# A change to a kernel

A Trainium2 kernel in Tile. Each change is traced through the code before it is run; then its result is given, and at the end why.

## The inputs

From the reference program:

~~~python
D_MODEL = 1024
BATCH = 1
SEQ = 512
DEPTH = 2
N_A_LAYERS = DEPTH // 2
N_B_LAYERS = DEPTH - N_A_LAYERS
CONV_WIDTH = 31
HEAD_DIM = 64
N_HEADS = D_MODEL // HEAD_DIM
N_KV_HEADS = N_HEADS // 4
GROUP = N_HEADS // N_KV_HEADS
WINDOW = 128
BLOCK = 128
N_BUCKETS = 32
MAX_DISTANCE = 128
D_FF = -(-8 * D_MODEL // (3 * 256)) * 256
EPS = 1e-6
NEG_INF = -1e30
kernel_name = "yoco_conformer_swa_sink_hybrid"
_drawn_inputs = setup_inputs
def setup_inputs(seed: int = 0) -> dict:
    key = jax.random.key(seed)
    ks = jax.random.split(key, 24)
    f32 = jnp.float32
    D, HD, KVD = D_MODEL, N_HEADS * HEAD_DIM, N_KV_HEADS * HEAD_DIM
    nrm = lambda k, shape, scale: jax.random.normal(k, shape, f32) * scale
    gain = lambda k, shape: 1.0 + 0.05 * jax.random.normal(k, shape, f32)
    return {
        "x": jax.random.normal(ks[0], (BATCH, SEQ, D), f32),
        "norm_mix": gain(ks[1], (DEPTH, D)),
        "norm_ffn": gain(ks[2], (DEPTH, D)),
        "conv_w_pw1": nrm(ks[3], (N_A_LAYERS, D, 2 * D), D ** -0.5),
        "conv_b_pw1": nrm(ks[4], (N_A_LAYERS, 2 * D), 0.02),
        "conv_w_dw": nrm(ks[5], (N_A_LAYERS, CONV_WIDTH, D), CONV_WIDTH ** -0.5),
        "conv_b_dw": nrm(ks[6], (N_A_LAYERS, D), 0.02),
        "conv_ln_g": gain(ks[7], (N_A_LAYERS, D)),
        "conv_ln_b": nrm(ks[8], (N_A_LAYERS, D), 0.02),
        "conv_w_pw2": nrm(ks[9], (N_A_LAYERS, D, D), D ** -0.5),
        "conv_b_pw2": nrm(ks[10], (N_A_LAYERS, D), 0.02),
        "norm_kv": gain(ks[11], (D,)),
        "w_kv": nrm(ks[12], (D, 2 * KVD), D ** -0.5),
        "w_q": nrm(ks[13], (N_B_LAYERS, D, HD), D ** -0.5),
        "w_o": nrm(ks[14], (N_B_LAYERS, HD, D), HD ** -0.5),
        "sinks": nrm(ks[15], (N_B_LAYERS, N_HEADS), 0.5),
        "rel_bias": nrm(ks[16], (N_BUCKETS, N_HEADS), 0.5),
        "ffn_w_up": nrm(ks[17], (DEPTH, D, 2 * D_FF), D ** -0.5),
        "ffn_w_down": nrm(ks[18], (DEPTH, D_FF, D), D_FF ** -0.5),
        "norm_final": gain(ks[19], (D,)),
    }
def setup_inputs(seed=0):
    import zlib
    import numpy as np
    out = dict(_drawn_inputs(seed))
    spreads = {}
    factors = {'conv_b_pw1': 3.659, 'conv_ln_b': 4.162, 'norm_kv': 4.739, 'sinks': 8.0}
    for name, (base, spread) in spreads.items():
        noise = np.random.default_rng([zlib.crc32(name.encode()), seed]).standard_normal(out[name].shape)
        drawn = base * np.exp(spread * noise) if base else spread * noise
        out[name] = __import__('jax').numpy.asarray(drawn.astype(out[name].dtype))
    for name, factor in factors.items():
        out[name] = (out[name] * factor).astype(out[name].dtype)
    return out
~~~

## The kernel

This version passes the check below. Parts that the changes do not touch are left out, as marked.

~~~python
from contextlib import ExitStack, nullcontext
import numpy as np
import concourse.bass as bass
import concourse.tile as tile
from concourse import mybir
from concourse.masks import make_identity
from concourse._compat import with_exitstack
F32 = mybir.dt.float32
F32R = mybir.dt.float32r
AF = mybir.ActivationFunctionType
ALU = mybir.AluOpType
PSUM = bass.MemoryType.PSUM
DRAM = bass.MemoryType.DRAM
P = 128
D = 1024
S = 512
FF = 2816
KT = D // P
FT = FF // P
TAPS = 31
PAD = TAPS - 1
NH = 16
HD = 64
NBLK = S // P
BAND = 2 * P
NBUCKET = 32
EPS = 1e-6
# ... lines 28 to 37 stand in the diff
ROUND_COLS = [4 * sum(ROUNDS[:ct]) for ct in range(KT + 1)]
Q_HEADS = [g * 8 + s * 4 + j for g in range(2) for j in range(4) for s in range(2)]
HEAD_COLS = np.concatenate([np.arange(h * HD, (h + 1) * HD) for h in Q_HEADS])
PARAM_COLS = {}
_c = 0
for _n, _k in (("mix0", 8), ("mix1", 8), ("ffn0", 8), ("ffn1", 8), ("b1", 16), ("bdw", 8),
               ("lng", 8), ("lnb", 8), ("b2", 8), ("kv", 8), ("fin", 8)):
    PARAM_COLS[_n] = _c
    _c += _k
NPARAM = _c
def chunk_plan():
    plan = []
    def pw1():
        plan.extend(("pw1", ct, half) for ct in range(KT) for half in range(2))
    def pw2():
        for g in range(2):
            for kp in range(KT // 2):
                plan.append(("pw2", kp, g))
    def ups(layer, lo, hi):
        for pair in range(lo, hi):
            if pair >= PLAIN[layer]:
                plan.extend(("prod", layer, pair, j) for j in range(7))
                continue
            for half in range(2):
                for which in range(2):
# ... lines 63 to 70 stand in the diff
                plan.append(("down", layer, kp, g))
    pw1()
    pw2()
    for part in HALVES0:
        ffn(0, *part)
    for part in range(2):
        for half in range(2):
            plan.append(("kv", part, half))
    for quarter in range(4):
        for half in range(2):
            plan.append(("q", half, quarter))
    for part in range(2):
        for g in range(2):
            for kp in range(2):
                plan.append(("o", part * 2 + kp, g))
    for part in HALVES1:
        ffn(1, *part)
    ups(1, *LAST)
    for kp in range(*LAST):
        for g in range(2):
            plan.append(("down", 1, kp, g))
    return plan
PLAN = chunk_plan()
CHUNKS = [c for c in dict.fromkeys(PLAN) if "prod" not in c[0]]
CHUNKS += [("up", layer, pair, half, which) for layer in range(2) for pair in range(PLAIN[layer], FT // 2)
           for which in range(2) for half in range(2)]
CHUNKS += [("dn", layer, key, half, which) for _, layer, key, j in (c for c in PLAN if c[0] == "dprod") if j == 0
           for which in range(2) for half in range(2)]
CHUNK_AT = {c: i for i, c in enumerate(CHUNKS)}
def lay_weights(w):
    out = np.zeros((len(CHUNKS), P, 1024), np.float32)
    q = w["w_q"][0][:, HEAD_COLS]
    o = w["w_o"][0][HEAD_COLS, :]
    for i, c in enumerate(CHUNKS):
# ... lines 105 to 117 stand in the diff
        else:
            src = {"pw2": w["conv_w_pw2"][0], "o": o}.get(c[0])
            if src is None:
                src = w["ffn_w_down"][c[1]]
            kp, g = c[-2], c[-1]
            t = src[kp * 256:(kp + 1) * 256, g * 512:(g + 1) * 512].reshape(2, P, 512)
        out[i, :, 0:t.shape[0] * t.shape[2]] = t.transpose(1, 0, 2).reshape(P, -1)
    return out
def lay_rounds(w):
    taps = w["conv_w_dw"][0].reshape(TAPS, KT, 4, 32)
    t = np.empty((4, 32, ROUND_COLS[-1]), np.float32)
    for ct, r in enumerate(ROUNDS):
        j = TAPS - N_DIAG[ct] - 4 * r
        part = taps[j:j + 4 * r, ct].reshape(r, 4, 4, 32)
        t[:, :, ROUND_COLS[ct]:ROUND_COLS[ct + 1]] = part.transpose(1, 3, 2, 0).reshape(4, 32, 4 * r)
    return t.reshape(P, -1)
def lay_params(w):
    vecs = {
# ... lines 136 to 139 left out
        "b2": w["conv_b_pw2"][0], "kv": w["norm_kv"], "fin": w["norm_final"],
    }
    return np.concatenate([vecs[n].reshape(-1, P) for n in PARAM_COLS]).T.copy()
def band_onehot():
    dist = np.arange(128)
    half = NBUCKET // 2
# ... lines 146 to 155 left out
def hybrid_trunk(ctx: ExitStack, tc: tile.TileContext, xT, W, prm_in, wdw_in, rnd_in, sinks, relb, onehot, fin, out):
    nc = tc.nc
    cpool = ctx.enter_context(tc.tile_pool(name="const", bufs=1))
    quads = ctx.enter_context(tc.tile_pool(name="quads", bufs=11))
    wpool = ctx.enter_context(tc.tile_pool(name="wts", bufs=4))
    tmp = ctx.enter_context(tc.tile_pool(name="tmp", bufs=5))
    small = ctx.enter_context(tc.tile_pool(name="small", bufs=4))
    ps = ctx.enter_context(tc.tile_pool(name="ps", bufs=8, space=PSUM))
    dpool = ctx.enter_context(tc.tile_pool(name="dram", bufs=1, space=DRAM))
    ctr = [0]
    def uid(s):
        ctr[0] += 1
        return f"{s}{ctr[0]}"
    def bank():
        return ps.tile([P, 512], F32, tag="bank", name=uid("bank"))
    def quad(dt=F32R):
        return quads.tile([P, 4, 512], dt, tag="quad", name=uid("quad"))
    def temp():
        return tmp.tile([P, 512], F32, tag="tmp", name=uid("tmp"))
    def f32(ap):
        return ap.bitcast(F32)
# ... lines 177 to 183 stand in the diff
    def width(i):
        return N_DOWN * 256 if PLAN[i][0] == "dprod" else 1024
    def load_block(i):
        kind, layer, key, j = PLAN[i]
        if j == 0:
            four[kind, layer, key] = str_pool[0].tile([P, 3, 1024], F32, tag="blocks", name=uid("blocks"))
        if j < 2:
            w = width(i)
# ... lines 192 to 198 stand in the diff
            if j:
                nc.sync.dma_start(f[:, 2, 0:w], part(1, 1))
    def block(i):
# ... lines 202 to 208 stand in the diff
            return a12
        if j == 2:
# ... lines 211 to 231 stand in the diff
                stream["dma"] += 1
                continue
            if raw_until[-4] >= stream["split"]:
                return
            raw_until.append(i)
            r = wpool.tile([P, 1024], F32, tag="raw", name=uid("raw"), bufs=4)
            nc.sync.dma_start(r, W[CHUNK_AT[PLAN[i]]])
            raws[i] = r
            stream["dma"] += 1
# ... lines 241 to 247 stand in the diff
            split_chunk(i)
    def split_chunk(i):
        r = block(i) if "prod" in PLAN[i][0] else raws.pop(i)
        w = width(i)
        stream["split"] = i + 1
        hi = wpool.tile([P, 1024], F32R, tag="whi", name=uid("whi"))[:, 0:w]
        lo = wpool.tile([P, 1024], F32R, tag="wlo", name=uid("wlo"))[:, 0:w]
        with ExitStack() as hold:
            for ins in held[0]:
                hold.enter_context(tc.issue_after(ins))
            done = (nc.scalar.copy(hi, r).ins, lo_engine[0].tensor_sub(lo, r, f32(hi)).ins)
        splits[i] = (hi, lo)
        return done
    class Turn:
        last = None
        def __call__(self, op, *args, **kw):
            with tc.issue_after(self.last) if self.last is not None else nullcontext():
                self.last = op(*args, **kw).ins
    jobs, background, rate, seen = [], [], [0], [0]
    def job(gen, *points):
        jobs.append([gen, points, 0])
    def due_at(points, g):
        for (g0, n0), (g1, n1) in zip(points, points[1:]):
# ... lines 271 to 273 left out
    def pace():
        g = seen[0] = seen[0] + 1
        for j in list(jobs):
            while j[2] < due_at(j[1], g):
# ... lines 278 to 281 left out
    def tick(n):
        while n > 0 and background:
            if next(background[0], "end") == "end":
                background.pop(0)
            else:
                n -= 1
    def flush():
        for j in jobs:
            for _ in j[0]:
                pass
        jobs.clear()
        tick(1 << 30)
    due = [0.0]
    def get(*key):
        advance()
        pace()
        due[0] += rate[0]
        tick(int(due[0]))
        due[0] -= int(due[0])
        i = stream["use"]
        assert PLAN[i] == key, (PLAN[i], key)
        stream["use"] += 1
        hi, lo = splits.pop(i)
        n = {"pw1": 4, "kv": 4, "up": 4, "q": 4, "prod": 4, "dprod": N_DOWN}.get(key[0], 2)
        sh = dict(a=n)
        return tuple(w.rearrange("p (a b) -> p a b", **sh) for w in (hi, lo))
# ... lines 308 to 315 left out
    def mm3(out, w, x, start, stop, **kw):
        nc.tensor.matmul(out, w[0], x[0], start=start, stop=False, **kw)
        nc.tensor.matmul(out, w[0], x[1], start=False, stop=False, **kw)
        nc.tensor.matmul(out, w[1], x[0], start=False, stop=stop, **kw)
# ... lines 320 to 325 left out
    HALF = (slice(0, 256), slice(256, 512))
# ... lines 327 to 337 left out
    for i in range(2):
        early.append(tuple(wpool.tile([P, 1024], dt, tag=tag, name=uid(tag), **kw) for dt, tag, kw in
# ... lines 340 to 358 left out
    idle = bank()
    for _ in range(N_WARM):
# ... lines 361 to 369 left out
    def col(name, i):
        c = PARAM_COLS[name] + i
        return prm[:, c:c + 1]
    class Rms:
# ... lines 374 to 378 left out
        def add(self, t, eng=nc.gpsimd, own=False):
            sq = temp()
            if own:
                eng.tensor_mul(sq, t, t)
            else:
                nc.scalar.square(sq, t)
            if eng in self.acc:
                eng.tensor_add(sq, self.acc[eng], sq)
            self.acc[eng] = sq
        def step1(self):
# ... lines 389 to 392 left out
            parts = [(i, a) for a in self.acc.values() for i in range(NBLK)]
            for n, (i, a) in enumerate(parts):
                self.matmul(st[:, i:i + 1], a[:, i * P:(i + 1) * P], ones_c, start=n == 0, stop=n == len(parts) - 1)
            ms = small.tile([P, 4], F32, tag="ms", name=uid("ms"))
            self.had = nc.vector.tensor_scalar(ms, st[:, 0:4], 1.0 / D, EPS, op0=ALU.mult, op1=ALU.add).ins
            self.rs = small.tile([P, 4], F32, tag="rs", name=uid("rs"))
            nc.gpsimd.tensor_tensor(self.rs, ms, mhalf, op=ALU.pow)
# ... lines 400 to 411 left out
    def new_bc():
        return tmp.tile([P, 512], F32, tag="rsbc", name=uid("rsbc"), bufs=1)
    def split_scaled(dst, src, g):
        nc.scalar.mul(dst[0], src, g)
        nc.vector.scalar_tensor_tensor(dst[1], src, g, f32(dst[0]), op0=ALU.mult, op1=ALU.subtract)
    def split(dst, src):
        nc.scalar.copy(dst[0], src)
        nc.vector.tensor_sub(dst[1], src, f32(dst[0]))
    def cut(pair, tok):
        return pair[0][:, tok], pair[1][:, tok]
    def down_group(keys, act_of):
        banks = [bank() for _ in range(4)]
        last = len(keys) - 1
        for ci, (key, kts) in enumerate(keys):
            whi, wlo = get(*key)
            order = [(k, m) for k in range(2) for m in range(4)]
            if ci == last:
                order = [(k, m) for m in range(4) for k in range(2)]
            for k, m in order:
# ... lines 431 to 442 stand in the diff
                t = h[g * 4 + m]
                nc.vector.tensor_add(t, banks[m], t)
                if on_h is not None:
                    on_h(g * 4 + m)
    def halves(t):
        return t.rearrange("p (m s) -> p m s", m=2)
    class Rights:
        SLOT = (0, 1, 2, 4, 5, 3, 6)
        def __init__(self):
            self.hi, self.lo = [], []
        def add(self):
            for t in (self.hi, self.lo):
                if len(t) < N_DOWN - 1:
                    q = quads.tile([P, 8, 256], F32R, tag="quad", name=uid("quad"))
                else:
                    q = hid_pool[0].tile([P, 8, 256], F32R, tag="hid", name=uid("hid"))
                t.append(q)
        def put(self, slot, src):
            n = src.shape[1]
            split(tuple(t[-1][:, slot:slot + n, :] for t in (self.hi, self.lo)), src)
        def finish(self, b1, b2):
            self.add()
# ... lines 465 to 468 left out
            nc.vector.scalar_tensor_tensor(b2[:, 0], t[:, 0], -1.0, b2[:, 1], op0=ALU.mult, op1=ALU.subtract)
            self.put(2, b2)
            self.put(4, t)
            nc.vector.scalar_tensor_tensor(b1[:, 1], b2[:, 0], -1.0, b1[:, 1], op0=ALU.mult, op1=ALU.subtract)
            self.put(6, b1[:, 1:2])
        def factor(self, j, k):
            return tuple(t[k][:, self.SLOT[j], :] for t in (self.hi, self.lo))
    def down_prod(layer, lo, hid, on_h):
        last = N_DOWN - 1
        for ms in range(2):
            a, b, c = (bank() for _ in range(3))
            def rows(half, tok):
                return hT[:, 4 * half + 2 * ms:4 * half + 2 * ms + 2, tok]
            def add(half, tok, src, op=ALU.add):
                t = rows(half, tok)
                nc.vector.tensor_tensor(t, t, src.rearrange("p (m s) -> p m s", m=2), op=op)
            def product(j, w, dst, ks, first, stop):
                order = [(k, m) for m in range(2) for k in ks] if len(ks) > 1 else [(k, m) for k in ks for m in range(2)]
                for n, (k, m) in enumerate(order):
                    sl = slice(m * P, (m + 1) * P)
                    mm3(dst[:, m * 256:(m + 1) * 256], (w[0][:, k, sl], w[1][:, k, sl]), hid.factor(j, k),
# ... lines 490 to 506 stand in the diff
            add(0, HALF[1], c)
            if on_h is not None:
                for m in range(2):
                    on_h(2 * ms + m)
            whole(6, a, False, True)
            add(1, HALF[0], a, ALU.subtract)
            if on_h is not None:
                for m in range(2):
                    on_h(4 + 2 * ms + m)
    def ffn_up(layer, lo, hi, xg, rms):
        hid = Act(2 * (hi - lo))
        def evac(pair, banks):
            rs_bc = rms.step2()
            for m in range(2):
                t1, t2 = temp(), temp()
                nc.vector.tensor_mul(t1, banks[m], rs_bc)
                nc.scalar.activation(t1, t1, AF.Silu)
                nc.vector.tensor_mul(t2, banks[2 + m], rs_bc)
                nc.gpsimd.tensor_mul(t2, t1, t2)
                split(hid[2 * (pair - lo) + m], t2)
        for pair in range(lo, hi):
            banks = [bank() for _ in range(4)]
            for half in range(2):
                for which in range(2):
                    whi, wlo = get("up", layer, pair, half, which)
                    order = [(k, m) for k in range(4) for m in range(2)]
                    if half == 1:
                        order = [(k, m) for m in range(2) for k in range(4)]
                    for k, m in order:
                        sl = slice(m * P, (m + 1) * P)
                        mm3(banks[which * 2 + m], (whi[:, k, sl], wlo[:, k, sl]), xg[half * 4 + k],
                            half == 0 and k == 0, half == 1 and k == 3)
                    if half == 0 and which == 1:
# ... lines 540 to 547 stand in the diff
            hi, lo = quad_of(j)
            if sign > 0:
                nc.scalar.copy(hi, src)
                nc.vector.tensor_sub(lo, src, f32(hi))
            else:
                nc.scalar.mul(hi, src, -1.0)
                nc.vector.scalar_tensor_tensor(lo, src, -1.0, f32(hi), op0=ALU.mult, op1=ALU.subtract)
        def quad_of(j):
            q = quads.tile([P, 2, 4, 256], F32R, tag="quad", name=uid("quad"))
            x[j] = q
            return tuple(q[:, n].rearrange("p k s -> p (k s)") for n in range(2))
        def rows(half):
            for k in range(4):
                i = half * 4 + k
                dst = tiles[half][:, 0:2].rearrange("p j (k s) -> p j k s", k=4)[:, :, k, :]
                row(i, dst)
                if k % 2:
                    yield
        (b11, b12), (b21, b22) = b
        yield from rows(0)
        parts(0, b11)
        yield
        yield from rows(1)
        parts(1, b21)
        yield
        nc.vector.tensor_sub(t3, b22, b12)
        nc.vector.tensor_sub(b12, b11, b12)
        yield
        nc.vector.tensor_add(b11, b22, b12)
        parts(2, b11, -1)
        yield
        parts(3, b12)
        yield
        parts(4, t3)
        yield
        parts(5, b22)
        yield
        nc.vector.tensor_sub(b21, b11, b21)
        parts(6, b21)
        yield
    def ffn_prod(layer, lo, hi, xs, rights=None):
        hid = Act(2 * (hi - lo)) if rights is None else rights
        for pair in range(lo, hi):
            a, b, c = (bank() for _ in range(3))
            g1, g2 = temp(), temp()
            def hidden(u, g, tok):
                nc.vector.scalar_tensor_tensor(g, u, -1.0, g, op0=ALU.mult, op1=ALU.mult)
                if rights is not None:
                    return
                i = 2 * (pair - lo)
                split(tuple(q[:, i % 4:i % 4 + 2, tok] for q in hid.q[i // 4]), halves(g))
            def product(j, dst, first, last):
                whi, wlo = get("prod", layer, pair, j)
                x = xs[j]
                for n, (k, m) in enumerate((k, m) for m in range(2) for k in range(4)):
                    sl = slice(m * P, (m + 1) * P)
                    mm3(dst[:, m * 256:(m + 1) * 256], (whi[:, k, sl], wlo[:, k, sl]), (x[:, 0, k, :], x[:, 1, k, :]),
                        first and n == 0, last and n == 7, skip_group_check=True)
            def copied(src):
                t = temp()
                nc.scalar.copy(t, src)
                return t
            product(0, a, True, False)
            nc.scalar.copy(g1, a)
            product(1, b, True, True)
            nc.vector.tensor_add(g1, b, g1)
            nc.scalar.activation(g1, g1, AF.Silu)
            product(2, a, False, False)
            nc.scalar.copy(g2, a)
            product(3, c, True, False)
            t3 = copied(c)
            product(4, a, False, False)
            nc.vector.tensor_add(t3, a, t3)
            product(5, c, False, True)
            nc.vector.tensor_add(g2, c, g2)
            nc.scalar.activation(g2, g2, AF.Silu)
            hidden(t3, g2, HALF[1])
            product(6, a, False, True)
            hidden(a, g1, HALF[0])
            if rights is not None:
                rights.finish(halves(g1), halves(g2))
        return hid
    class Next:
# ... lines 631 to 633 left out
        def on_h(self, i):
# ... lines 635 to 648 left out
    with conv_stage:
# ... lines 650 to 670 left out
        x = Act(KT)
        y = four_by()
        slots = four_by()
# ... lines 674 to 680 left out
        tables = [quads.tile([P, 64, 32], F32, tag="quad", name=uid("tables")) for _ in range(2)]
        sel3 = cv.tile([P, 3], F32, tag="sel", name="sel", bufs=1)
# ... lines 683 to 685 left out
        nc.vector.scalar_tensor_tensor(sel, ident[:, 64:128:32], 1.0 / D, sel, op0=ALU.mult, op1=ALU.add)
        def next_of(kind, tiles):
            used[kind] += 1
            return tiles[used[kind] % len(tiles)]
        acts, dves = Turn(), Turn()
        weights_of = {}
        for ct, r in enumerate(ROUNDS):
            at = ROUND_COLS[ct] - ROUND_COLS[ct // 4 * 4]
            weights_of[ct] = tables[ct // 4][:, at:at + 4 * r, :]
        def round_weights(cts, after=None):
            for ct in cts:
                at, n = ROUND_COLS[ct], 4 * ROUNDS[ct]
                with tc.issue_after(after) if after is not None else nullcontext():
                    after = nc.vector.tensor_mul(weights_of[ct], eye.unsqueeze(1).to_broadcast([P, n, 32]),
                                                 rnd[:, at:at + n].unsqueeze(2).to_broadcast([P, n, 32])).ins
            return after
        for k in range(KT):
            g = col("mix0", k)
            acts(nc.scalar.mul, x[k][0], h[k], g)
            dves(nc.vector.scalar_tensor_tensor, x[k][1], h[k], g, f32(x[k][0]), op0=ALU.mult, op1=ALU.subtract)
            for i, a, b in {0: ((0, 0, 256),), 1: ((0, 256, 512),), 2: ((0, 512, 1024),),
                            4: ((1, 0, 256),), 5: ((1, 256, 512),), 6: ((1, 512, 1024),)}.get(k, ()):
# ... lines 708 to 713 stand in the diff
        rms0 = Rms(new_bc(), in_turn)
        total = None
        for k in range(KT):
            sq = temp()
            acts(nc.scalar.square, sq, h[k])
            if total is not None:
                dves(nc.vector.tensor_add, sq, total, sq)
            total = sq
            if k == 2:
                held[0] = (acts.last, dves.last)
                acts.last, dves.last = split_chunk(2)
        rms0.acc[nc.vector] = total
        held[0] = (acts.last, dves.last)
        split_limit[0] = 5
        copies = Turn()
        class Conv:
# ... lines 730 to 735 left out
            def project(self, inside):
                ct = self.ct
                self.lin, self.gt = bank(), bank()
                for half in range(2):
                    whi, wlo = get("pw1", ct, half)
                    order = [(k, w) for k in range(4) for w in (1, 0)]
                    if half:
                        order = [(k, w) for w in (1, 0) for k in range(4)] if ct else order
                    for n, (k, w) in enumerate(order):
                        sl = slice(w * P, (w + 1) * P)
                        mm3_in_turn((self.lin, self.gt)[w], (whi[:, k, sl], wlo[:, k, sl]), x[half * 4 + k],
                                    half + k == 0, half == 1 and k == 3)
                        inside(half, n)
            def gate(self):
                ct = self.ct
                rs_bc = rms0.step2()
                a = self.a = cv.tile([P, PAD + S], F32, tag="apad", name=uid("apad"), bufs=3)
# ... lines 753 to 755 left out
                gated = nc.scalar.activation(sig, sig, AF.Sigmoid, bias=col("b1", KT + ct)).ins
# ... lines 757 to 761 left out
                row = PAD + S
# ... lines 763 to 782 left out
            def rounds(self, half=None):
                if not self.n_diag:
                    self.c = bank()
                tok, c = (slice(0, S), self.c) if half is None else (HALF[half], self.c[half])
# ... lines 787 to 794 left out
            def products(self):
                ct, acc = self.ct, None
                for j in range(self.nd, self.j0):
                    pr = next_of(0, slots)
                    src = self.a[:, j:j + S]
# ... lines 800 to 808 left out
            def taps(self):
                ct, nd, c = self.ct, self.nd, bank()
                for i in range(nd):
                    src, to = self.a[:, i:i + S], y[ct] if i == nd - 1 else c
# ... lines 813 to 818 left out
            def last(self):
# ... lines 820 to 834 left out
        def sums(*cts):
            if st[0] is None:
                st[0] = bank()
            src = []
            for i in cts:
                sq = next_of(1, sqs)
                nc.scalar.square(sq, y[i])
                src += [y[i], sq]
            for n, t in enumerate(src):
                in_turn(st[0][n * 32:(n + 1) * 32, :], ones32, t, start=cts[0] == 0, stop=cts[0] == KT - 2 - n // 2 * 2)
        def idle(n):
            t = bank()
            for _ in range(n):
                in_turn(t, ones_m, y[0], start=True, stop=True)
# ... lines 849 to 855 left out
        def last_sums(b, c, half):
            tok = HALF[half]
            halves_turn(nc.vector.tensor_copy, y[KT - 1][:, tok], c[half])
            sq = next_of(1, sqs)
            silu_after.append(nc.scalar.square(sq[:, tok], c[half]).ins)
            for i, t in enumerate((y[KT - 1], sq)):
                for n in range(2 * half, 2 * half + 2):
                    in_turn(b[:, 2 * n + i:2 * n + i + 1], t[:, n * P:(n + 1) * P], inv_d, start=False,
                            stop=i == 1 and n == NBLK - 1)
        halves_turn, silu_after = Turn(), []
        def scales(b):
            with tc.issue_after(silu_after[-1]):
                nc.scalar.activation(warm, warm, AF.Silu)
            dve = Turn()
            mv, m2, var, rr = (small.tile([P, 4], F32, tag=n, name=uid(n)) for n in ("mv", "m2", "var", "rr"))
            dve(nc.vector.tensor_copy, mv, b[:, 0:8:2])
            dve(nc.vector.tensor_mul, m2, mv, mv)
# ... lines 873 to 879 stand in the diff
        def inside(ct):
            def at(half, n):
                if ct == 1 and (half, n) == (0, 5):
                    rms0.step1()
                    round_weights((0, 1, 2, 3), rms0.had)
                if ct == 1 and (half, n) == (1, 1):
                    rms0.step2()
                    convs[0].gate()
                    split_limit[0] = 2 * KT
                    held[0] = (convs[0].gated,)
# ... lines 890 to 892 left out
                if half == 1 and n == 7 and ct == 2:
                    convs[0].rounds()
                    convs[0].last()
                if half == 0 and n == 7 and 3 <= ct < KT - 2:
                    convs[ct - 2].rounds()
                    convs[ct - 2].last()
# ... lines 899 to 902 left out
                        table_rows()
                    if ct == 4:
                        shift_rows()
                    if ct in (5, 6):
                        sums(2 * ct - 10, 2 * ct - 9)
            return at
        table_in()
        for ct, c in enumerate(convs):
# ... lines 911 to 918 stand in the diff
        split_limit[0] = 1 << 30
        held[0] = (tapped.last, convs[KT - 2].joined)
        advance()
        end = convs[KT - 1]
        end.diagonals()
        sums(KT - 4, KT - 3)
        sums(KT - 2)
        b = None
        for half in range(2):
            end.rounds(half)
            end.join(half)
            b = means() if b is None else b
            last_sums(b, end.c, half)
        pm, prs = scales(b)
        z = Act(KT)
        dve, act, ts = Turn(), Turn(), [temp() for _ in range(KT)]
        for i in range(KT):
            t, ln = ts[i], dict(scale=col("lng", i), bias=col("lnb", i))
# ... lines 937 to 946 left out
        dve(nc.vector.tensor_sub, z[KT - 1][1], ts[KT - 1], f32(z[KT - 1][0]))
    def pw2(z, nxt):
        for g in range(2):
            banks = down_group([(("pw2", kp, g), 2 * kp) for kp in range(KT // 2)], lambda kt: z[kt])
            for m in range(4):
                i = g * 4 + m
                nc.vector.scalar_tensor_tensor(h[i], banks[m], col("b2", i), h[i], op0=ALU.add, op1=ALU.add)
                nxt.on_h(i)
    attn = ExitStack()
    def open_blocks():
        blocks = ExitStack()
        str_pool[0] = blocks.enter_context(tc.tile_pool(name="blocks", bufs=2))
        hid_pool[0] = blocks.enter_context(tc.tile_pool(name="hid", bufs=2))
        dma_ahead[0] = 9
        return blocks
    def close_blocks(blocks):
        blocks.close()
        str_pool[0] = hid_pool[0] = None
        dma_ahead[0] = 6
    blocks = open_blocks()
    def read_bias():
        for p in range(0, P, 16):
            yield
# ... lines 970 to 989 stand in the diff
            ffn_part(layer, part, right, None, on_h if part == parts - 1 else None)
        return right
    n0 = Next(("ffn0",))
    pw2(z, n0)
    nxt = Next(("kv", "mix1"))
    if True:
        ffn_parts(0, 4, n0, nxt.on_h)
        close_blocks(blocks)
        bias = attn.enter_context(tc.tile_pool(name="table", bufs=1)).tile([P, NH, BAND], F32, tag="bias", name="bias")
        job(read_bias(), (seen[0], 0), (seen[0] + 4, 9))
        at = attn.enter_context(tc.tile_pool(name="attn", bufs=2))
        x, rms = nxt.x, nxt.rms
        background.append(nxt.later())
        rate[0] = 2
        xkv = x["kv"]
        kq = quads.tile([P, 2, 2, 512], F32R, tag="quad", name="kq")
        vq = quads.tile([P, 4, 2, 2, HD], F32, tag="quad", name=uid("vq"))
        kb = [bank() for _ in range(2)]
        for half in range(2):
            whi, wlo = get("kv", 0, half)
# ... lines 1010 to 1023 stand in the diff
                        half == 0 and k == 0, half == 1 and k == 3)
            if half == 0:
                rs_bc = rms.step2()
                rs = rms.rs
                for m in range(2):
                    t = temp()
                    nc.vector.tensor_mul(t, kb[m], rs_bc)
                    split((kq[:, 0, m, :], kq[:, 1, m, :]), t)
        flush()
        rate[0] = 0
# ... lines 1034 to 1038 left out
        def query(gp, jp, on_step=None):
            qs[gp, jp] = None
            banks = [bank() for _ in range(2)]
            for half in range(2):
                whi, wlo = get("q", half, 2 * gp + jp)
                order = [(k, m) for k in range(4) for m in range(2)]
                if half == 1:
                    order = [(k, m) for m in range(2) for k in range(4)]
                for n, (k, m) in enumerate(order):
                    sl = slice(m * P, (m + 1) * P)
                    mm3_in_turn(banks[m], (whi[:, k, sl], wlo[:, k, sl]), xq[half * 4 + k], half == 0 and k == 0, half == 1 and k == 3)
                    if half == 1 and k == 3:
# ... lines 1051 to 1054 left out
                        split((qs[gp, jp][:, m, :], qs[gp, jp][:, 2 + m, :]), t)
                    if n == 2 and on_step is not None:
                        on_step()
        class Unit:
# ... lines 1059 to 1105 left out
            def values(self):
# ... lines 1107 to 1115 left out
                hi, lo = (os_[gp, jp][:, 2 * a:2 * a + 2, self.qt] for a in range(2))
                src = po.rearrange("p (j q) -> p j q", j=2)
# ... lines 1118 to 1140 left out
        for part in range(2):
            for g in range(2):
                chunks = [get("o", part * 2 + kp, g) for kp in range(2)]
                for ms in ((0, 1), (2, 3)):
                    banks = {m: bank() for m in ms}
                    order = [(kt, m) for kt in range(4) for m in ms]
                    for n, (kt, m) in enumerate(order):
                        sl = slice(m * P, (m + 1) * P)
# ... lines 1149 to 1159 left out
    blocks = open_blocks()
    right = ffn_parts(1, len(HALVES1), nxt)
    hid = ffn_prod(1, *LAST, right)
    close_blocks(blocks)
    res = ctx.enter_context(tc.tile_pool(name="res", bufs=2))
    gain = res.tile([P, D], F32, tag="gain", name="gain", bufs=1)
    nc.sync.dma_start(gain, fin.to_broadcast([P, D]))
    chunks = {}
    class Block:
# ... lines 1169 to 1177 left out
        def down(self, kp, g):
            if (kp, g) not in chunks:
                chunks[kp, g] = get("down", 1, kp, g)
            whi, wlo = chunks[kp, g]
# ... lines 1182 to 1208 left out
    pairs = range(*LAST)
# ... lines 1210 to 1225 left out
def kernel(**inputs):
# ... lines 1227 to 1242 left out
    args = [nc.dram_tensor(n, a.shape, mybir.dt.from_np(a.dtype), kind="ExternalInput").ap()
            for n, a in arrays.items()]
    args.append(nc.dram_tensor("out_0_dram", (S, D), F32, kind="ExternalOutput").ap())
# ... lines 1246 to 1249 left out
~~~

## The check

Each version is built for the chip and then run in the instruction-level simulator with its race detector on. The run must end, and the outputs must be finite and agree with the reference within bounds. A version can fail by a data race, a semaphore race, a deadlock, NaN or inf, wrong values, a read of memory that it has not written, or a refusal by the build. The simulator fills memory that was never written with NaN and refuses most reads of bytes that still belong to an earlier tile. Tile gives a tile its slot at its first write; tiles of one tag take their slots in the order in which the code first writes them, while other ready work may be reordered; a deadlock over slots is found when the kernel is built.

## Change 1, to the kernel above

~~~diff
--- before.py
+++ after.py
@@ -28,10 +28,12 @@
 NEG = -1e30
 N_WARM = 9
 HALVES0 = ((0, 2), (2, 5), (5, 8), (8, 11))
-HALVES1 = ((0, 2), (2, 5), (5, 8), (8, 9))
+HALVES1 = ((0, 3), (3, 6), (6, 9))
 PLAIN = (2, 2)
 LAST = (9, 11)
 N_DOWN = 3
+D_ORDER = (0, 1, 3, 2, 4, 5, 6)
+KV_ORDER = (0, 1, 4, 5, 2, 3, 6, 7)
 ROUNDS = (3, 4, 3, 4, 3, 4, 4, 5)
 N_DIAG = (0, 0, 0, 0, 0, 0, 0, 4)
 N_DVE = (9, 8, 9, 8, 9, 8, 8, 4)
@@ -63,8 +65,8 @@
                     plan.append(("up", layer, pair, half, which))
     def ffn(layer, lo, hi):
         ups(layer, lo, hi)
-        if hi - lo == N_DOWN:
-            plan.extend(("dprod", layer, (lo, ms), j) for ms in range(2) for j in range(7))
+        if lo:
+            plan.extend(("dprod", layer, (lo, ms), j) for ms in range(2) for j in D_ORDER)
             return
         for g in range(2):
             for kp in range(lo, hi):
@@ -105,13 +107,14 @@
         if c[0] == "pw1":
             t = w["conv_w_pw1"][0].reshape(2, 4, P, 2, KT, P)[c[2], :, :, :, c[1]].reshape(4, P, 2 * P)
         elif c[0] in ("kv", "up", "q"):
+            order = KV_ORDER if c[0] == "kv" else range(KT)
             if c[0] == "q":
                 src, half, col = q, c[1], c[2] * 256
             elif c[0] == "kv":
                 src, half, col = w["w_kv"], c[2], c[1] * 256
             else:
                 src, half, col = w["ffn_w_up"][c[1]], c[3], c[4] * FF + c[2] * 256
-            t = src[half * 512:(half + 1) * 512, col:col + 256].reshape(4, P, 256)
+            t = src.reshape(KT, P, -1)[list(order[half * 4:half * 4 + 4]), :, col:col + 256]
         elif c[0] == "dn":
             (lo, ms), half, which = c[2:]
             t = w["ffn_w_down"][c[1]].reshape(FT // 2, 2, P, 2, 2, 256)[lo:lo + N_DOWN, half, :, which, ms]
@@ -177,7 +180,7 @@
     stream = {"dma": 0, "split": 0, "use": 0}
     raws, splits = {}, {}
     str_pool, hid_pool = [None], [None]
-    SPLIT_AHEAD, dma_ahead = 3, [6]
+    split_ahead, dma_ahead = [3], [6]
     lo_engine = [nc.vector]
     split_limit, held = [2 * KT], [()]
     four = {}
@@ -192,7 +195,7 @@
             def part(half, which):
                 return W[CHUNK_AT[{"prod": "up", "dprod": "dn"}[kind], layer, key, half, which]][:, 0:w]
             f = four[kind, layer, key]
-            r = raws[i] = wpool.tile([P, 1024], F32, tag="raw", name=uid("raw"), bufs=4)
+            r = four[kind, layer, key, j] = wpool.tile([P, 1024], F32, tag="raw", name=uid("raw"), bufs=4)
             nc.sync.dma_start(r[:, 0:w], part(j, 0))
             nc.sync.dma_start(f[:, j, 0:w], part(0, 1))
             nc.gpsimd.dma_start(f[:, j, 0:w], part(1 - j, 1 - j), accum_op=ALU.add)
@@ -202,7 +205,7 @@
         kind, layer, key, j = PLAN[i]
         w = width(i)
         s1, s3, a22 = (four[kind, layer, key][:, n, 0:w] for n in range(3))
-        a11, a12 = raws[i - j][:, 0:w], raws[i - j + 1][:, 0:w] if j else None
+        a11, a12 = (four[kind, layer, key, n][:, 0:w] if (kind, layer, key, n) in four else None for n in range(2))
         if j == 0:
             return a11
         if j == 1:
@@ -211,21 +214,20 @@
             nc.vector.tensor_add(a11, s1, a11)
             nc.vector.tensor_add(a12, a12, a11)
             return a11
-        if j == 6:
-            raws.pop(i - 6), raws.pop(i - 5)
         return (s1, s3, a12, a22)[j - 3]
-    raw_until, block_until = [-1] * 4, [-1] * 2
+    raw_until, block_until, factors_on = [-1] * 4, [-1] * 2, [False]
     def load(upto):
         while stream["dma"] < min(len(PLAN), upto):
             i = stream["dma"]
             kind, j = PLAN[i][0], PLAN[i][-1]
             if "prod" in kind:
-                if str_pool[0] is None or j == 0 and block_until[-2] >= stream["split"]:
+                if str_pool[0] is None or j == 0 and (
+                        block_until[-2] >= stream["split"] or factors_on[0] and block_until[-1] >= 0):
                     return
                 if j < 2:
                     if raw_until[-4] >= stream["split"]:
                         return
-                    raw_until.append(i + (2, 4)[j])
+                    raw_until.append(i + (3, 4)[j])
                 if j == 0:
                     block_until.append(i + 6)
                 load_block(i)
@@ -241,7 +243,7 @@
     def advance():
         u = stream["use"]
         load(u + dma_ahead[0])
-        while stream["split"] < min(len(PLAN), u + SPLIT_AHEAD, split_limit[0]):
+        while stream["split"] < min(len(PLAN), u + split_ahead[0], split_limit[0]):
             i = stream["split"]
             if i >= stream["dma"]:
                 return
@@ -431,12 +433,17 @@
                 sl = slice(m * P, (m + 1) * P)
                 mm3(banks[m], (whi[:, k, sl], wlo[:, k, sl]), act_of(kts + k), ci == 0 and k == 0, ci == last and k == 1)
         return banks
-    def ffn_part(layer, part, xg, rms=None, on_h=None):
+    def ffn_part(layer, part, xg, rms=None, on_h=None, right=None):
         lo, hi = (HALVES0, HALVES1)[layer][part]
-        if hi - lo == N_DOWN:
+        if lo:
             down_prod(layer, lo, ffn_prod(layer, lo, hi, xg, Rights()), on_h)
             return
-        hid = ffn_prod(layer, lo, hi, xg) if rms is None else ffn_up(layer, lo, hi, xg, rms)
+        plain = PLAIN[layer]
+        hids = [ffn_up(layer, lo, plain, xg, rms)]
+        if hi > plain:
+            flush()
+            hids.append(ffn_prod(layer, plain, hi, right))
+        hid = [t for pairs, n in zip(hids, (plain - lo, hi - plain)) for t in (pairs[i] for i in range(2 * n))]
         for g in range(2):
             banks = down_group([(("down", layer, kp, g), 2 * (kp - lo)) for kp in range(lo, hi)], lambda kt: hid[kt])
             for m in range(4):
@@ -490,17 +497,17 @@
                         first and n == 0, stop and n == len(order) - 1, skip_group_check=True)
             def whole(j, dst, first, stop):
                 product(j, get("dprod", layer, (lo, ms), j), dst, range(N_DOWN), first, stop)
-            w0, w1 = (get("dprod", layer, (lo, ms), j) for j in range(2))
-            product(0, w0, a, range(last), True, False)
-            product(1, w1, b, range(last), True, False)
-            product(0, w0, a, [last], False, False)
-            add(0, HALF[0], a)
-            product(1, w1, b, [last], False, True)
-            add(0, HALF[0], b)
+            split_ahead[0] = 2
+            parts = [(j, get("dprod", layer, (lo, ms), j), dst) for j, dst in zip(D_ORDER[:3], (a, b, c))]
+            split_ahead[0] = 3
+            for ks in (range(last), [last]) if ms == 0 else (range(N_DOWN),):
+                for (j, w, dst), half, tok, op in zip(parts, (0, 0, 1), (HALF[0], HALF[0], HALF[1]),
+                                                      (ALU.add, ALU.add, ALU.subtract)):
+                    product(j, w, dst, ks, ks[0] == 0, j == 1 and ks[-1] == last)
+                    if ks[-1] == last:
+                        add(half, tok, dst, op)
             whole(2, a, False, False)
             add(0, HALF[1], a)
-            whole(3, c, True, False)
-            add(1, HALF[1], c, ALU.subtract)
             whole(4, a, False, False)
             add(1, HALF[1], a, ALU.subtract)
             whole(5, c, False, True)
@@ -540,8 +547,7 @@
                         rms.step1()
             evac(pair, banks)
         return hid
-    def right_factors(row, x):
-        tiles = [str_pool[0].tile([P, 3, 1024], F32, tag="blocks", name=uid("blocks")) for _ in range(2)]
+    def right_factors(row, x, tiles):
         b = [[t[:, n] for n in range(2)] for t in tiles]
         t3 = tiles[0][:, 2]
         def parts(j, src, sign=1):
@@ -708,6 +714,8 @@
                 r, hi, lo = (t[:, a:b] for t in early[i])
                 acts(nc.scalar.copy, hi, r)
                 dves(nc.vector.tensor_sub, lo, r, f32(hi))
+            if k in (1, 3):
+                dves.last = round_weights((4, 5, 6) if k == 1 else (7,), dves.last)
         for i in range(2):
             splits[i] = early[i][1:]
         load(4)
@@ -873,7 +881,6 @@
             dve(nc.vector.scalar_tensor_tensor, var, b[:, 1:8:2], EPS, m2, op0=ALU.add, op1=ALU.subtract)
             nc.gpsimd.tensor_tensor(rr, var, mhalf, op=ALU.pow)
             pm = spread(mv, in_turn)
-            idle(1)
             prs = spread(rr, in_turn)
             idle(2)
             return pm, prs
@@ -911,8 +918,6 @@
             c.project(inside(ct))
             if ct:
                 c.begin()
-            if ct == 1:
-                round_weights((4, 5, 6, 7), c.gated)
         for c in convs[KT - 4:KT - 1]:
             c.rounds()
             c.last()
@@ -970,20 +975,25 @@
             nc.sync.dma_start(bias[p:p + 16, :, :],
                               bass.AP(tensor=fd.tensor, offset=fd.offset + 127 - p,
                                       ap=[[NH * 3 * P - 1, 16], [3 * P, NH], [1, BAND]]))
-    def factors(gain, n, x):
-        for _ in range(4):
+    def factors(gain, n, x, idle, tiles):
+        for _ in range(idle):
             yield
         rs2 = n.rms.step2().rearrange("p (j s) -> p j s", j=2)
         def row(i, dst):
             nc.vector.scalar_tensor_tensor(dst, h[i].rearrange("p (j s) -> p j s", j=2), col(gain, i), rs2,
                                            op0=ALU.mult, op1=ALU.mult)
-        yield from right_factors(row, x)
+        yield from right_factors(row, x, tiles)
+        factors_on[0] = False
     def ffn_parts(layer, parts, n, on_h=None):
         gain = n.gains[0]
         right = {}
-        background.append(factors(gain, n, right))
-        rate[0] = 1.5
-        ffn_part(layer, 0, n.x[gain], n.rms)
+        factors_on[0] = True
+        tiles = [str_pool[0].tile([P, 3, 1024], F32, tag="blocks", name=uid("blocks")),
+                 hid_pool[0].tile([P, 2, 1024], F32, tag="hid", name=uid("hid"))]
+        block_until.append(-1)
+        idle, rate[0] = ((4, 1.5), (6, 2))[layer]
+        background.append(factors(gain, n, right, idle, tiles))
+        ffn_part(layer, 0, n.x[gain], n.rms, right=right)
         flush()
         rate[0] = 0
         for part in range(1, parts):
@@ -1010,14 +1020,14 @@
             for k in range(4):
                 for m in range(2):
                     sl = slice(m * P, (m + 1) * P)
-                    mm3(kb[m], (whi[:, k, sl], wlo[:, k, sl]), xkv[half * 4 + k],
+                    mm3(kb[m], (whi[:, k, sl], wlo[:, k, sl]), xkv[KV_ORDER[half * 4 + k]],
                         half == 0 and k == 0, half == 1 and k == 3)
         rms.step1()
         vb = [bank() for _ in range(4)]
         for half in range(2):
             whi, wlo = get("kv", 1, half)
             for k in range(4):
-                xh, xl = xkv[half * 4 + k]
+                xh, xl = xkv[KV_ORDER[half * 4 + k]]
                 for n in range(4):
                     ts = slice(n * P, (n + 1) * P)
                     mm3(vb[n][:, 0:256], (xh[:, ts], xl[:, ts]), (whi[:, k, :], wlo[:, k, :]),
~~~

### Trace

1. The diff, hunk by hunk.
- `HALVES1` becomes three parts; `D_ORDER` and `KV_ORDER` are new.
- `PLAN`: every part with `lo` nonzero takes `dprod`, in `D_ORDER`.
- `lay_weights`: rows of kv chunks are permuted.
- `split_ahead` becomes a list; prod raw tiles move from `raws` to `four[..., j]`.
- `load`: `raw_until` uses `(3, 4)`; a `factors_on` gate acts on tag `blocks`.
- `ffn_part`: plain pairs, then a `flush()` and a prod pair, feeding one `down_group`.
- `down_prod`: products 0, 1, 3 run first, into banks a, b, c.
- `right_factors`: its second tile moves to tag `hid`.
- Conv: `round_weights` for cts 4 to 7 move earlier; an `idle(1)` goes.
- `factors_on`, `block_until.append(-1)`, and idle and rate per layer are added in `ffn_parts`.
- K and V matmuls read `xkv[KV_ORDER[...]]`.

2. Do plan and code agree? Layer 1 part 0 is (0, 3). `ups` gives pairs 0 and 1 as 8 `up` chunks and pair 2 as 7 `prod`; then come 6 `down` with kp 0 to 2. With L the first position: ups L..L+7, prod L+8..L+14, down L+15..L+20. The code runs `ffn_up(layer, 0, 2)`, `ffn_prod(layer, 2, 3, right)`, then `down_group` per g over kp 0..2, so the `PLAN[i] == key` assert holds. Parts (3,6) and (6,9), and layer 0's parts 1 to 3, all have 3 pairs = `N_DOWN`. `hid` has 4 + 2 = 6 entries, and `2 * (kp - lo) + k` reaches 5. In layer 0, `plain` = hi = 2, so one `Act` of 4 is used.

3. Weight layout. `src.reshape(KT, P, -1)[list, :, col:col+256]` gives (4, 128, 256). For `up` and `q` the list is 0..3 or 4..7, the old rows. For kv, half 0 holds 0,1,4,5, and the matmuls read `xkv[KV_ORDER[half * 4 + k]]`, the same permutation for both K and V. The array type of `w` is set in left-out lines; a plain list index suits numpy.

4. Blocks with the new order. Position p+2 now carries j=3, returning s1. Only j=0's load writes s1, and j=2 merely reads it (`tensor_add(a11, s1, a11)`). At p+3, j=2 updates a11 and a12; j=5 at p+5 returns a12. Raw lifetimes: tile 0 until i+3, exact for `dprod` and one late for `prod`; tile 1 at i+1+4 = p+5. Is a12 asked for before it exists? Only j=0 may see None, and it returns a11.

5. Can raw slots stall? Before an advance, split is about u+2. L+8 needs raw_until L+4 < split, so u = L+3. Down L+17 needs 11+L < split, u = L+10; L+18 needs L+13 < split, u = L+12. Each is loaded well before its use, so no `splits.pop` misses.

6. Three held weight pairs against `whi`/`wlo` with 4 slots. With `split_ahead[0] = 2`, the third get at u = p+2 splits up to p+3. Live: p, p+1, p+2, p+3, exactly 4. Back at 3, the get of p+3 splits p+4 and p+5, into slots whose products p and p+1 are already emitted. The suspected deadlock closes on the line `split_ahead[0] = 2`.

7. PSUM in `down_prod`. For ms 0, the first pass uses ks 0,1 with `ks[0] == 0` true, so each of a, b, c gets a start on its n = 0 matmul. The second pass uses ks [2], start false. The Trainium skill states that a start clears the bank's bits and later matmuls overwrite where the bit is clear, so m = 1 overwrites first and adds later. The three groups sit in three banks. The adds are a to half 0 HALF0, b likewise, c subtracted from half 1 HALF1, the same as the removed lines; j=2,4,6 still join a and j=5 joins c. For ms 1, one pass over 3 ks gives the same sums. Factor slots come through `SLOT[j]`, unchanged.

8. `blocks`, 2 slots. Layer 0: first prod is at 36, loadable from u = 28; `tiles[0]` is first written at call 5, u = 27. Gate: `block_until[-1]` = -1 lets one block in, then 42 blocks the next until `factors_on` clears. Layer 1: block L+8 loads at u = L+3 in `advance`, then `tiles[0]` at call 7 of the same get; both slots are free. L+21 waits for the generator's end, which `flush()` forces before pair 2; then `block_until[-2]` is -1 and `tiles[0]`'s readers are all emitted. L+28 needs split > L+14. No circular wait arises.

9. Tag `hid`, 2 slots: `tiles[1]` is [P, 2, 1024] F32 = 8192 bytes, equal to [P, 8, 256]. It is read only through n = 0, 1; t3 stays in `tiles[0][:, 2]`. It dies at the flush, before the first `Rights` third pair.

10. Quads, 11 slots, layer 1 part 0. x takes 4 and hid 2. At rate 2, the get of L+7 makes call 16: six idle, parts 0 at call 9, 1 at 12, 2 at 14, 3 at 15, 4 at 16. Total 4 + 2 + 5 = 11, exact. Parts 5 and 6 come in `flush()`, after the last matmul reading x. Then 2 + 7 + `Act(2)` 2 = 11. Part 1's four quads of `Rights` replace those four, after the downs are emitted. It fits, assuming attention quads have no later reader; the o-projection precedes.

11. Does `factors` call `step2` too soon? Layer 1 reaches it at L+3; `step1` follows L+1's matmuls. Layer 0: u = 27 against 25. Ordered.

12. Moved `round_weights`. Cts 4..6 and 7 write 12+16+16+20 = 64 columns, the whole of `tables[1]`. The names `eye` and `rnd` must be written before k = 1; those writers are in left-out lines. Broadcast reads keep their form on VectorE. `dves.last` receives an instruction, as `Turn` expects. The removed `idle(1)` matmuls fed nothing.

13. Weighing. No fault follows from the printed lines. The riskiest access is the quads count at L+7, exactly 11, closed by `idle, rate[0] = ((4, 1.5), (6, 2))[layer]` with the `flush()` placed after `ffn_up`. The residual doubt is the early read of `rnd` and `eye`. The forecast is a pass.

Verdict before the run: it passes the check (chance of passing: 82 in 100).

### Result

The version passed the check.

## Why change 1 passed

A near version deadlocked:

~~~text
DeadlockException: Deadlock detected!
Tile blocks975_7135 (needed by I-7224, InstTensorScalarPtr from kernel.py::983) is waiting for a slot of tag 'blocks' of pool 'blocks' (bufs=2); all of that tag's slots are held by blocks969_7119, blocks974_7134.
Tile raw1023_7479 (needed by I-7480, InstDMACopy from kernel.py::239) is waiting for a slot of tag 'raw' of pool 'wts' (bufs=4); all of that tag's slots are held by raw1012_7355, raw1017_7418, raw984_7184, raw993_7283.
Tile whi1020_7449 (needed by I-7451, InstTensorCopy from kernel.py::259) is waiting for a slot of tag 'whi' of pool 'wts' (bufs=4); all of that tag's slots are held by whi1013_7359, whi1015_7388, whi1018_7420, whi994_7285.
[cut]
~~~

From that version to this one (the hunks that bear on the fault; 2 others are left out):

~~~diff
--- before.py
+++ after.py
@@ -222,5 +222,6 @@
             kind, j = PLAN[i][0], PLAN[i][-1]
             if "prod" in kind:
-                if str_pool[0] is None or j == 0 and block_until[-2] >= stream["split"]:
+                if str_pool[0] is None or j == 0 and (
+                        block_until[-2] >= stream["split"] or factors_on[0] and block_until[-1] >= 0):
                     return
                 if j < 2:
@@ -547,6 +548,5 @@
             evac(pair, banks)
         return hid
-    def right_factors(row, x):
-        tiles = [str_pool[0].tile([P, 3, 1024], F32, tag="blocks", name=uid("blocks")) for _ in range(2)]
+    def right_factors(row, x, tiles):
         b = [[t[:, n] for n in range(2)] for t in tiles]
         t3 = tiles[0][:, 2]
@@ -983,10 +983,15 @@
             nc.vector.scalar_tensor_tensor(dst, h[i].rearrange("p (j s) -> p j s", j=2), col(gain, i), rs2,
                                            op0=ALU.mult, op1=ALU.mult)
-        yield from right_factors(row, x)
+        yield from right_factors(row, x, tiles)
+        factors_on[0] = False
     def ffn_parts(layer, parts, n, on_h=None):
         gain = n.gains[0]
         right = {}
-        background.append(factors(gain, n, right))
-        rate[0] = 1.5
+        factors_on[0] = True
+        tiles = [str_pool[0].tile([P, 3, 1024], F32, tag="blocks", name=uid("blocks")),
+                 hid_pool[0].tile([P, 2, 1024], F32, tag="hid", name=uid("hid"))]
+        block_until.append(-1)
+        idle, rate[0] = ((4, 1.5), (6, 2))[layer]
+        background.append(factors(gain, n, right, idle, tiles))
         ffn_part(layer, 0, n.x[gain], n.rms, right=right)
         flush()
~~~

The easiest place to break is the two-slot tag `blocks` in layer 1's first part. There `advance()` loads the block for prod pair 2 (position L+8) at the get of L+3, before the factor generator writes its first tile in that same get.

The near version took both factor tiles from that tag: `tiles = [str_pool[0].tile(...) for _ in range(2)]`. Its message has `blocks975_7135`, needed by the `scalar_tensor_tensor` of `row`, waiting while `blocks969_7119` and `blocks974_7134` hold both slots. `uid` counts up by one per tile and `load_block` names a raw tile right after each streamed block, so the adjacent 974 and 975 are the two factor tiles of that list and 969 is the streamed block.

That block is released only after its last split. The splits need `whi` slots, which free only as products run, and product 1 reads `x[1]`, built from `b21` in the missing tile. The other held slot, `tiles[0]`, is stuck as well, because `nc.vector.tensor_sub(t3, b22, b12)` still needs `b22` from the missing tile. That closes the cycle; the whi wait is a link of it, and the raw wait is likely a consequence.

Here the second tile is `hid_pool[0].tile([P, 2, 1024], ...)`, so `tiles[0]` and one streamed block fill the two slots. The gate `factors_on[0] and block_until[-1] >= 0` keeps a second streamed block out until the generator ends. What the gate alone prevents was not run. The rule, slots held until their readers are done, comes from the message and the code.

On a chip. No chip run of this version is shown, and a pass in the simulator leaves that open.

The trace in hindsight. Steps 8 and 9 decided it: one streamed block beside `tiles[0]`, and the second tile in `hid`.

Step 8 is false at "loadable from u = 28". Position 36 also needs `raw_until[-4]` = 32 below `stream["split"]`, which is u + 2 before the split, so it loads at u = 31. The conclusion is unaffected.

The result settles the doubt about the early `round_weights` reading `rnd` and `eye`, and the count of exactly 11 quads, as far as the simulator goes. Both rested on left-out lines: the writers of `rnd` and `eye`, and the body of `Act`.

To carry over. When a first part gains streamed blocks that share a slot tag with background tiles, list the first writes in code order and check that no streamed block takes a slot needed by the tiles its own products wait for.
